# Adaptive-norm transformer block with convolution, attention and product-key expert layer

A Trainium2 kernel in raw Bass, and a series of changes to it. Each change is traced through the code, then its result is given.

Weights stream as units through a ring of four `stage` slots: SP loads unit n once `w_split` reaches n - 3, the scalar engine rounds it into `w_hi` (`w_round`), the pool or the vector engine subtracts to form `w_lo` (`w_split`), and PE multiplies both (`w_used`). Units 0 to 67 are the block's own projections, units 68 to 195 the expert slabs read from `u_d`, and units 196 to 323 those read from `v_d`; the pool splits units 54 to 109. For the first 384 tokens PE computes all 128 slabs densely, and the vector engine weights their results with what is stored in `g_d`. For the last 128 tokens the pool gathers one row per pick into four `rows` buffers (`row_in`), the vector engine reduces each against `htok` (`dot_ok`), and that count lets the pool refill the buffer. Before and between the first of these dots the vector engine runs four `indices` passes: the first gives the pool its row numbers (`idx_ok`), and the results of the other three PE transposes (`ijt_ok`) and the scalar engine copies out (`ijt_cp`).

## The inputs

The reference program's inputs, by name, type and shape:

~~~text
x: float32 [1, 512, 1024]
c: float32 [1, 1024]
w_ada: float32 [1, 1024, 6144]
b_ada: float32 [1, 6144]
norm1_g: float32 [1, 1024]
norm2_g: float32 [1, 1024]
w_in: float32 [1, 1024, 4608]
conv_dw: float32 [1, 31, 512]
conv_b: float32 [1, 512]
conv_ln_g: float32 [1, 512]
conv_ln_b: float32 [1, 512]
w_conv_out: float32 [1, 512, 1024]
q_norm_g: float32 [1, 64]
k_norm_g: float32 [1, 64]
rel_bias: float32 [1, 8, 257]
w_attn_out: float32 [1, 512, 1024]
w_out: float32 [1, 1024, 1024]
peer_wq: float32 [1, 1024, 2048]
peer_keys: float32 [1, 8, 2, 128, 128]
peer_u: float32 [1, 16384, 1024]
peer_v: float32 [1, 16384, 1024]
~~~

## The kernel

This version passes the check below. Parts that the changes do not touch are left out, as marked.

~~~python
from contextlib import ExitStack
import numpy as np
import concourse.bass as bass
from concourse import mybir
ACT = mybir.ActivationFunctionType
ALU = mybir.AluOpType
AX = mybir.AxisListType
F32 = mybir.dt.float32
F32R = mybir.dt.float32r
U32 = mybir.dt.uint32
P = 128
T = 512
D = 1024
DC = D // P
TT = T // P
EPS = 1e-6
HEADS = 8
HD = 64
CHUNK = 64
TAPS = 31
CC = 4
PH = 8
TOPK = 16
NKEY = 128
LOWEST = -3.0e38
MASKED = -1e30
RING = 4
COL = {}
# ... lines 29 to 33 left out
PAR_COLS = _at
GLU0, QK0, V0, MIX0 = 0, 8, 16, 20
MIX = []
for _m in range(DC):
    MIX += [("gate", _m, 0), ("gate", _m, 1)]
    if _m == 1:
        MIX += [("out", 0), ("out", 1)]
    if _m > 1:
        MIX += [("out", _m)]
WOUT0 = MIX0 + len(MIX)
WQ0 = WOUT0 + DC
FRONT = WQ0 + 2 * PH
SLABS = NKEY
VBASE = FRONT + SLABS
UNITS = VBASE + SLABS
TB = 32
SC = 5
LAG = 3
ND = T - P
DT = ND // P
GT = DT
PICKS = PH * TOPK
EXP_SLAB = 19
LIST_SLABS = (27, 32, 37)
G_FIRST = 40
G_UNITS = 8
G_TURNS = ND // (2 * TB)
G_LAST = G_FIRST + G_TURNS * G_UNITS
POOL_FIRST, POOL_LAST = WQ0 + 2, FRONT + G_FIRST + 2
assert LIST_SLABS[-1] + 1 < G_FIRST and G_LAST < SLABS
EARLY_DOTS = 16
EARLY_SLAB = 24
EARLY_TURNS = 3
G_DOTS = 12
DOTS_A = EARLY_DOTS + G_TURNS * G_DOTS
LATE_TURNS = (SLABS - 4 - G_LAST) // 4
assert DOTS_A + 4 * (LATE_TURNS + 1) == PICKS
ACT_HOTS = (1, 3, 4, 6, 7)
C_RING = 8
C_LEAD = 3
ADA = 6 * DC
ADA_FIRST = 2 * DC
def block_program(nc, w_front, w_ada, c_d, par_d, const_d, selt_d, x_d, toep_d, keys_d, u_d, v_d, u_rows_d, g_d, a_d, x2_d, out_d):
    ctx = ExitStack()
    with ctx:
        def sb(name, shape, dt=F32):
            return ctx.enter_context(nc.sbuf_tensor("sb_" + name, shape, dt))
        def sem(name):
            return ctx.enter_context(nc.semaphore(name))
        w_hi = sb("w_hi", [P, RING, 1024], F32R)
        w_lo = sb("w_lo", [P, RING, 1024], F32R)
        act_hi = sb("act_hi", [P, DC, T], F32R)
        act_lo = sb("act_lo", [P, DC, T], F32R)
        mix_hi = sb("mix_hi", [P, DC, T], F32R)
        mix_lo = sb("mix_lo", [P, DC, T], F32R)
# ... lines 89 to 104 left out
        def col(name, i=0, n=1):
            return par[:, COL[name][0] + i:COL[name][0] + i + n]
        def at(off, shape):
            n = int(np.prod(shape))
            v = scr[:, off:off + n]
            if len(shape) == 2:
                return v.rearrange("p (a b) -> p a b", b=shape[1])
            if len(shape) == 3:
                return v.rearrange("p (a b c) -> p a b c", b=shape[1], c=shape[2])
            return v
        vtok = at(0, [TT, 512])
        y = at(2048, [CC, T])
        U_W = TAPS - 1 + T
# ... lines 118 to 133 left out
        IJW = 3
        wf = wide[:, :, :].rearrange("p a b -> p (a b)")
        def wat(off, n):
            return wf[:, off:off + n]
# ... lines 138 to 166 left out
        bank = [ctx.enter_context(nc.psum_tensor(f"bank{b}", [P, 512], F32)) for b in range(8)]
        SB = bank[0:4]
        STAT, XB = bank[1], (bank[2], bank[3])
        UB = bank[4:8]
# ... lines 171 to 243 left out
        row_in = [sem(f"row_in{i}") for i in range(4)]
        dot_ok = sem("dot_ok")
        d4_ok = sem("d4_ok")
        g3_ok = sem("g3_ok")
# ... lines 248 to 252 left out
        def sums_read(n):
            if n < QK0:
                return (sig_ok if n % 2 == 0 else u_ok), n // 2 + 1
            if n < V0:
                return sq_ok, DC + n - QK0 + 1
            if n < MIX0:
                return v_ok, n - V0 + 1
            if n < WOUT0:
                kind = MIX[n - MIX0]
                return (m_ok, kind[1] + 1) if kind[0] == "out" else (sig_ok, CC + 2 * kind[1] + kind[2] + 1)
            return (x2_ok, n - WOUT0 + 1) if n < WQ0 else (qf_ok, n - WQ0 + 1)
        block = ctx.enter_context(nc.Block())
        @block.sync
        def _(sp):
            sp.dma_start(x[:, :, :], x_d.rearrange("c p t -> p c t")).then_inc(x_in, 16)
            def load(n, slot, src):
                if not isinstance(n, int) or n >= RING:
                    sp.wait_ge(w_split, n - RING + 1)
                return sp.dma_start(stage[:, slot, :], src.rearrange("a p n -> p (a n)"))
            def load_ada(n, k):
                if not isinstance(n, int) or n >= 4:
                    sp.wait_ge(ada_used, n - 3)
                src = w_ada[n:n + 1] if isinstance(n, int) else w_ada[bass.ds(n, 1)]
                sp.dma_start(ada[:, k, :], src.rearrange("a p n -> p (a n)")).then_inc(ada_in[k], 16)
            for n in range(4):
                load_ada(n, n)
            with sp.Fori(1, 3) as turn:
                for k in range(4):
                    load_ada(turn * 4 + k, k)
            for n in range(RING):
                slot = n
                load(n, slot, w_front[n:n + 1]).then_inc(w_in[slot], 16)
            for n in range(12, ADA_FIRST):
                load_ada(n, n % 4)
            with sp.Fori(1, FRONT // RING) as turn:
                for slot in range(RING):
                    load(turn * RING + slot, slot, w_front[bass.ds(turn * RING + slot, 1)]).then_inc(w_in[slot], 16)
            with sp.Fori(0, SLABS // RING) as turn:
                for slot in range(RING):
                    load(turn * RING + (FRONT + slot), slot, u_d[bass.ds(turn * RING + slot, 1)]).then_inc(w_in[slot], 16)
            def slab_load(k, s, first=False):
                if not first:
                    sp.wait_ge(c_mul, k * 4 - 4)
                for i in range(2):
                    sp.wait_ge(a_out[i], k * 32 + 32)
                sp.dma_start(gtile[:, s, :, :, :].rearrange("p b j t -> p b (j t)"),
                             g_d[:, :, bass.ds(k * 4 * TB, 4 * TB)].rearrange("b p n -> p b n")
                             ).then_inc(gt_in[s], 16)
                sp.dma_start(atile[:, s, :, :], a_d[bass.ds(k * 4, 4)].rearrange("a p t -> p a t")
                             ).then_inc(at_in[s], 16)
# ... lines 303 to 305 left out
            def v_loads(half, s):
                for slot in range(RING):
                    load(half * RING + (VBASE + slot), slot, v_d[bass.ds(half * RING + slot, 1)]).then_inc(w_in[slot], 16)
                if s is not None:
                    slab_load(half + 1, s)
            v_loads(0, None)
            slab_load(1, 1, True)
            with sp.Fori(0, SLABS // RING // 2 - 1) as tt2:
                v_loads(tt2 * 2 + 1, 0)
                v_loads(tt2 * 2 + 2, 1)
            v_loads(SLABS // RING - 1, None)
            sp.dma_start(wide[:, :, :], x2_d.rearrange("c p t -> p c t")).then_inc(x2_in, 16)
            for m in range(DC):
# ... lines 319 to 323 left out
        def _(pool):
            nc.gpsimd.memset(u[:, :, 0:TAPS - 1], 0.0).then_inc(msk_ok, 1)
            for h in range(HEADS):
                if h >= 2:
                    pool.wait_ge(sb_ok, TT * (h - 1))
                pool.dma_start(toep[:, h % 2, :], toep_d[:, h, :]).then_inc(toep_in[h % 2], 16)
                pool.wait_ge(toep_in[h % 2], 16 * (h // 2 + 1))
                nc.gpsimd.memset(toep[0:CHUNK, h % 2, T - CHUNK:T], MASKED).then_inc(msk_ok, 1)
            pool.wait_ge(o_ok, HEADS)
            for n in range(ADA_FIRST, ADA):
                if n >= ADA_FIRST + 2:
                    pool.wait_ge(ada_used, n - 1)
                pool.dma_start(ada2[:, n % 2, :], w_ada[n]).then_inc(ada2_in[n % 2], 16)
            pool.wait_ge(m_ok, DC)
            pool.dma_start(keys[:, :, :], keys_d).then_inc(keys_in, 16)
            def split_unit(n, slot):
                pool.wait_ge(w_round, n + 1)
                if isinstance(n, int):
                    pool.wait_ge(w_split, n)
                else:
                    pool.nop(nofuse=True)
                nc.gpsimd.tensor_tensor(w_lo[:, slot, :], stage[:, slot, :], w_hi[:, slot, :].bitcast(F32),
                                        ALU.subtract).then_inc(w_split, 1)
            for n in range(POOL_FIRST, WQ0 + 4):
                split_unit(n, n % RING)
            pool.wait_ge(a_pre, 2 * DC)
            pool.dma_start(x2_d.rearrange("c p t -> p c t"), x[:, :, :]).then_inc(x2_out, 16)
            with pool.Fori(WQ0 // RING + 1, (FRONT + EARLY_SLAB) // RING) as turn:
                for slot in range(RING):
                    split_unit(turn * RING + slot, slot)
            pool.wait_ge(x2_out, 16)
            pool.wait_ge(idx_ok, 1)
            def gather(which, k, b, table):
                nc.gpsimd.tensor_copy(idxc[:, b:b + 1], idx3[:, which, bass.ds(k, 1)]).then_inc(col_ok, 1)
                pool.wait_ge(col_ok, k + (which * PICKS + 1))
                pool.nop(nofuse=True)
                pool.indirect_dma_start(rows[:, b, :], None, table,
                                        bass.IndirectOffsetOnAxis(ap=idxc[:, b:b + 1], axis=0)
                                        ).then_inc(row_in[b], 16)
            for b in range(4):
                split_unit(FRONT + EARLY_SLAB + b, b)
                gather(0, b, b, u_rows_d)
            def u_gather(t, b):
                pool.wait_ge(dot_ok, t * 4 + (b - 3))
                gather(0, t * 4 + b, b, u_rows_d)
            with pool.Fori(1, EARLY_TURNS) as t:
                for b in range(4):
                    split_unit(t * 4 + (FRONT + EARLY_SLAB + b), b)
                    u_gather(t, b)
            for n in range(FRONT + EARLY_SLAB + 4 * EARLY_TURNS, POOL_LAST - 2):
                split_unit(n, n % RING)
            for b in range(4):
                u_gather(EARLY_TURNS, b)
                if b % 2:
                    split_unit(POOL_LAST - 2 + b // 2, (POOL_LAST - 2 + b // 2) % RING)
            with pool.Fori(EARLY_TURNS + 1, PICKS // 4) as t:
                for b in range(4):
                    u_gather(t, b)
            v_rows_d = v_d.rearrange("j i d -> (j i) d")
            for b in range(4):
                pool.wait_ge(dot_ok, PICKS - 3 + b)
                gather(1, b, b, v_rows_d)
            def late_gathers(t):
                for b in range(4):
                    pool.wait_ge(acc_ok, t * 4 + (b - 2))
                    gather(1, t * 4 + b, b, v_rows_d)
            with pool.Fori(1, PICKS // 4) as t:
                late_gathers(t)
        def round_unit(act, n, slot):
            act.wait_ge(w_in[slot], 16 * (n // RING + 1) if isinstance(n, int) else n[1])
            nn = n if isinstance(n, int) else n[0]
            if not isinstance(n, int) or n >= RING:
                act.wait_ge(w_used, nn - RING + 1)
            nc.scalar.activation(w_hi[:, slot, :], stage[:, slot, :], ACT.Copy).then_inc(w_round, 1)
        @block.scalar
        def _(act):
# ... lines 400 to 407 left out
            def square(src, used):
                nonlocal squares
                if used > 0:
                    act.wait_ge(sq_used, used)
                nc.scalar.activation(sq[:, squares % 2, :], src, ACT.Square).then_inc(sq_ok, 1)
                squares += 1
# ... lines 414 to 420 left out
            def act_round(m, done):
                nonlocal hi
                act.wait_ge(a_pre, done + m + 1)
                nc.scalar.activation(act_hi[:, m, :], tmp[:, m % 2, :], ACT.Copy).then_inc(a_hi, 1)
                hi += 1
# ... lines 426 to 453 left out
            for s in range(HEADS * TT + LAG + 1):
# ... lines 455 to 467 left out
                if 0 <= r < HEADS * TT:
                    h, q = divmod(r, TT)
                    if h >= 2:
                        act.wait_ge(o_ok, h - 1)
# ... lines 472 to 487 left out
            def mix_evac(n):
                kind = MIX[n - MIX0]
                if kind[0] == "gate":
                    _, m, br = kind
                    act.wait_ge(w_used, n + 1)
                    if m >= 2:
                        act.wait_ge(m_ok, m - 1)
                    nc.scalar.activation(gate[:, 2 * (m % 2) + br, :], UB[n % 4][:, :], ACT.Sigmoid).then_inc(sig_ok, 1)
# ... lines 496 to 513 left out
            def merged_round(m):
                nonlocal hi
                if m == 0:
                    act.wait_ge(w_used, WOUT0 - 1)
                act.wait_ge(m_ok, m + 1)
                nc.scalar.activation(act_hi[:, m, :], wide[:, m, :], ACT.Copy).then_inc(a_hi, 1)
                hi += 1
            for m in range(DC):
                merged_round(m)
            for n in range(WOUT0, WQ0):
                m = n - WOUT0 - 1
                if m >= 0:
# ... lines 526 to 537 left out
            def wq_evac(c):
                n = WQ0 + c
                act.wait_ge(w_used, n + 1)
                if c >= 2:
                    act.wait_ge(ks_ok, c - 1)
                nc.scalar.activation(qf[:, c % 2, :], UB[n % 4][:, :], ACT.Copy).then_inc(qf_ok, 1)
            def ks_evac(c):
                act.wait_ge(ks_ok, c + 1)
                nc.scalar.activation(scores[:, :, c, :], XB[c % 2][:, :].rearrange("p (t k) -> p t k", t=TT),
                                     ACT.Copy).then_inc(sc_ok, 1)
            for c in range(2 * PH):
                if c >= 1:
                    wq_evac(c - 1)
                round_unit(act, WQ0 + c + 3, (WQ0 + c + 3) % RING)
                if c >= 2:
                    ks_evac(c - 2)
            wq_evac(2 * PH - 1)
            ks_evac(2 * PH - 2)
            ks_evac(2 * PH - 1)
            def slab(t, per, b, first=False):
                q = t * per + b
                if not first:
                    k = (b - 1) % 4
                    act.wait_ge(w_used, q + FRONT)
                    if not isinstance(q, int) or q >= 3:
                        act.wait_ge(a_out[k % 2], (t * (per // 2) + (b - 1) // 2) * 16)
                    nc.scalar.activation(ga[:, k % 2, :], UB[k][:, 0:ND], ACT.Gelu).then_inc(ge_ok, 1)
                turns = t * (per // 4) + (FRONT // RING + 1 + (b + 3) // 4)
                round_unit(act, (q + (FRONT + 3), turns * 16), (b + 3) % RING)
                if not first:
                    act.wait_ge(ge_ok, q)
                    src, dst = ga[:, k % 2, :], a_d[bass.ds(q - 1, 1)].rearrange("a p t -> p (a t)")
                    act.dma_start(dst, src).then_inc(a_out[k % 2], 16)
            for q in range(G_FIRST):
                slab(0, 4, q, q == 0)
                if q == EXP_SLAB:
                    for tt in range(TT):
                        act.wait_ge(tk_ok, tt + 1)
                        v = top[:, tt, :, :].rearrange("p h k -> p (h k)")
                        nc.scalar.activation(v, v, ACT.Exp).then_inc(te_ok, 1)
                if q - 1 in LIST_SLABS:
                    tt = LIST_SLABS.index(q - 1)
                    act.wait_ge(ijt_ok, tt + 1)
                    for c in range(3):
                        nc.scalar.activation(ijt[:, c, tt * P:(tt + 1) * P], XB[tt % 2][:, c * P:(c + 1) * P],
                                             ACT.Copy, scale=-1.0 if c == 1 else 1.0).then_inc(ijt_cp, 1)
            def g_turn(it, first):
                n_hot = len(ACT_HOTS)
                for b in range(G_UNITS):
                    for c0 in range(0, n_hot, 2):
                        some = range(c0, min(c0 + 2, n_hot))
                        for c in some:
                            if not (first and b == 0):
                                act.wait_ge(g_ok, it * (2 * TB // 4) + (2 * b + ACT_HOTS[c] // 4 - 1))
                            jcol = ijt[:, 1, bass.ds(it * (2 * TB) + (8 * b + ACT_HOTS[c]), 1)]
                            if not (first and b == 0 and c < 2):
                                act.wait_ge(hotw_ok, it * (n_hot * G_UNITS) + (b * n_hot + c - 1))
                            nc.scalar.activation(zsq[:, (b * n_hot + c) % 2, :], iota, ACT.Square, bias=jcol
                                                 ).then_inc(z_ok, 1)
                        for c in some:
                            wcol = ijt[:, 2, bass.ds(it * (2 * TB) + (8 * b + ACT_HOTS[c]), 1)]
                            act.wait_ge(z_ok, it * (n_hot * G_UNITS) + (b * n_hot + c + 1))
                            nc.scalar.activation(hot[:, ACT_HOTS[c], 1, :], zsq[:, (b * n_hot + c) % 2, :], ACT.Relu,
                                                 scale=-4.0, bias=wcol).then_inc(hotw_ok, 1)
                    slab(it, G_UNITS, G_FIRST + b)
                    for j in (2 * b, 2 * b + 1):
                        s, o = divmod(4 * j, TB)
                        if o == 0 and not first:
                            act.wait_ge(gw_out[s], it * 16)
                        act.wait_ge(g_ok, it * (2 * TB // 4) + (j + 1))
                        nc.scalar.activation(gb[:, s, :, o:o + 4].rearrange("p j t -> p t j"),
                                             bank[j % 4][:, :].rearrange("p (t j) -> p t j", t=4),
                                             ACT.Copy).then_inc(g_cp, 1)
                        if o == TB - 4:
                            act.wait_ge(g_cp, it * (2 * TB // 4) + (j + 1))
                            act.dma_start(g_d[bass.ds(it * 2 + s, 1)].rearrange("a p n -> p (a n)"),
                                          gb[:, s, :, :].rearrange("p j t -> p (j t)")).then_inc(gw_out[s], 16)
            g_turn(0, True)
            with act.Fori(1, G_TURNS) as it:
                g_turn(it, False)
            with act.Fori(G_LAST // 4, SLABS // 4 - 1) as turn:
                for b in range(4):
                    slab(turn, 4, b)
            def coefficients(r, b):
                act.wait_ge(c_mul, r + 1)
                act.wait_ge(w_used, r + (VBASE - C_RING + 1))
                nc.scalar.activation(mix_hi[:, b % C_RING, 0:ND], cf[:, b % 2, :], ACT.Copy).then_inc(c_hi, 1)
            for b in range(4):
                slab(SLABS // 4 - 1, 4, b)
                if b:
                    coefficients(b - 1, b - 1)
                if b == 2:
                    act.wait_ge(d4_ok, PICKS // 4)
                    nc.scalar.activation(g3, dots, ACT.Gelu).then_inc(g3_ok, 1)
            def v_turn(t, last):
                for b in range(C_RING):
                    r = t * C_RING + b
                    if isinstance(t, int) and r == 0:
                        slab_end()
                    if not (last and b + 3 >= C_RING):
                        turns = t * 2 + (VBASE // RING + 1 + (b + 3) // 4)
                        round_unit(act, (r + (VBASE + 3), turns * 16), (b + 3) % RING)
                    if not (last and b + C_LEAD >= C_RING):
                        coefficients(r + C_LEAD, b + C_LEAD)
            def slab_end():
                act.wait_ge(w_used, VBASE)
                act.wait_ge(a_out[1], 16 * (SLABS // 2 - 1))
                nc.scalar.activation(ga[:, 1, :], UB[3][:, 0:ND], ACT.Gelu).then_inc(ge_ok, 1)
                act.wait_ge(ge_ok, SLABS)
                act.dma_start(a_d[SLABS - 1], ga[:, 1, :]).then_inc(a_out[1], 16)
            v_turn(0, False)
            with act.Fori(1, SLABS // C_RING - 1) as t:
                v_turn(t, False)
            v_turn(SLABS // C_RING - 1, True)
        @block.vector
        def _(dve):
            count = {"step": 0}
            def link(ins):
                count["step"] += 1
                ins.then_inc(step, 1)
                dve.wait_ge(step, count["step"])
            def mark(ins):
                count["step"] += 1
                ins.then_inc(step, 1)
                return count["step"]
            def split_unit(n, slot):
                dve.wait_ge(w_round, n + 1)
                nc.vector.tensor_tensor(w_lo[:, slot, :], stage[:, slot, :], w_hi[:, slot, :].bitcast(F32),
                                        ALU.subtract).then_inc(w_split, 1)
            lo = 0
            def lo_part(dst, src, hi_ap):
                nonlocal lo
                dve.wait_ge(a_hi, lo + 1)
                nc.vector.tensor_tensor(dst, src, hi_ap.bitcast(F32), ALU.subtract).then_inc(a_lo, 1)
                lo += 1
            def ada_unit(n, src, by, arrived, value):
                dve.wait_ge(arrived, value)
                nc.vector.tensor_tensor_reduce(src, src, by, 1.0, 0.0, ALU.mult, ALU.add,
                                               mod[:, n:n + 1]).then_inc(ada_used, 1)
            def ada_rest(n):
                if n == ADA_FIRST:
                    dve.wait_ge(cond_ok, 2)
                ada_unit(n, ada2[:, n % 2, :], cond2, ada2_in[n % 2], 16 * ((n - ADA_FIRST) // 2 + 1))
            dve.wait_ge(par_in, 32)
            link(nc.vector.tensor_scalar(small[:, 40:41], col("qg"), HD ** -0.5, None, ALU.mult))
            def norm_scale(width):
                count["ms"] = count.get("ms", 0) + 1
                nc.vector.tensor_scalar(rstd, STAT[:, :], 1.0 / width, EPS, ALU.mult, ALU.add).then_inc(ms_ok, 1)
                dve.wait_ge(rt_ok, count["ms"])
                link(nc.vector.reciprocal(rstd, rstd))
            def modulated(a0, b0, w_first):
                for m in range(DC + 1):
# ... lines 690 to 697 left out
                    if m >= 1:
                        lo_part(act_lo[:, m - 1, :], tmp[:, (m - 1) % 2, :], act_hi[:, m - 1, :])
                    if m in (3, 5) and w_first is not None:
                        split_unit(w_first + (m - 3) // 2, (w_first + (m - 3) // 2) % RING)
            dve.wait_ge(cond_ok, 1)
# ... lines 703 to 760 left out
            def o_lo(pair):
                nonlocal lo
                dve.wait_ge(a_hi, lo + 1)
                nc.vector.tensor_tensor(mix_lo[:, CC + pair, :], UB[2 + pair % 2][:, :],
                                        mix_hi[:, CC + pair, :].bitcast(F32), ALU.subtract).then_inc(a_lo, 1)
                lo += 1
# ... lines 767 to 789 left out
            def merge(m):
                n = MIX0 + MIX.index(("out", m))
                dve.wait_ge(w_used, n + 1)
                dve.wait_ge(sig_ok, CC + 2 * m + 2)
                a = mark(nc.vector.tensor_tensor(gate[:, 2 * (m % 2), :], gate[:, 2 * (m % 2), :], UB[n % 4][:, :], ALU.mult))
                b = mark(nc.vector.tensor_tensor(gate[:, 2 * (m % 2) + 1, :], gate[:, 2 * (m % 2) + 1, :], XB[m % 2][:, :],
                                                 ALU.mult))
                dve.wait_ge(step, b)
                nc.vector.tensor_tensor(wide[:, m, :], gate[:, 2 * (m % 2), :], gate[:, 2 * (m % 2) + 1, :],
                                        ALU.add).then_inc(m_ok, 1)
# ... lines 800 to 816 left out
            for n in range(MIX0 + 3, WOUT0):
                split_unit(n + 2, (n + 2) % RING)
                ada_rest(ADA_FIRST + n - MIX0)
                if MIX[n - 1 - MIX0][0] == "out":
# ... lines 821 to 830 left out
            link(nc.vector.tensor_tensor(small[:, 16:24], small[:, 16:24], col("g2", 0, DC), ALU.mult))
            for n in range(WOUT0, WQ0 + 1):
                if n < WQ0:
                    split_unit(n + 2, (n + 2) % RING)
                    ada_rest(ADA_FIRST + n - MIX0)
                m = n - 1 - WOUT0
# ... lines 837 to 846 left out
            def topk(tt, h):
                if h == 0 and tt == 0:
                    dve.wait_ge(a_lo, lo)
                dve.wait_ge(sc_ok, 2 * h + 2)
# ... lines 851 to 886 left out
            eq4 = hot16.rearrange("p (h k r) -> p h k r", h=PH, k=TOPK)
            def indices(at_, tt, part):
                pv = pos[:, tt, :, :].rearrange("p h k -> p (h k)")
                if part == 0:
                    mark(nc.vector.tensor_scalar(ranku[:, 0, :], pv, 4, None, ALU.logical_shift_right))
                    mark(nc.vector.tensor_scalar(ranku[:, 1, :], pv, 15, None, ALU.bitwise_and))
                    link(nc.vector.tensor_copy(sif, si[:, tt, :, :].rearrange("p c k -> p (c k)")))
                    link(nc.vector.tensor_copy(rank[:, :, :], ranku[:, :, :]))
                    if at_ >= 2:
                        dve.wait_ge(ijt_ok, at_ - 1)
                if part < 2:
                    link(nc.vector.tensor_tensor(eq, rank[:, part, :].rearrange("p (c o) -> p c o", o=1).to_broadcast(
                        [P, P, TOPK]), iota16.rearrange("p (o r) -> p o r", o=1).to_broadcast([P, P, TOPK]),
                        ALU.is_equal))
                if part < 2:
                    six = sif.rearrange("p (h two r) -> p h two r", h=PH, two=2)[:, :, part:part + 1, :]
                    link(nc.vector.tensor_tensor(eq4, eq4, six.to_broadcast([P, PH, TOPK, TOPK]), ALU.mult))
                    link(nc.vector.tensor_reduce(ijw[:, part, :], eq, AX.X, ALU.add))
                if part == 2:
                    dve.wait_ge(te_ok, TT)
                    e = top[:, tt, :, :]
                    link(nc.vector.tensor_reduce(small[:, 64:72], e, AX.X, ALU.add))
                    link(nc.vector.reciprocal(small[:, 72:80], small[:, 64:72]))
                    nc.vector.tensor_tensor(ijw[:, 2, :].rearrange("p (h k) -> p h k", h=PH), e,
                                            small[:, 72:80].rearrange("p (h o) -> p h o", o=1).to_broadcast(
                                                [P, PH, TOPK]), ALU.mult).then_inc(ijw_ok, 1)
                    dve.wait_ge(ijw_ok, at_ + 1)
                    if tt == GT:
                        mark(nc.vector.scalar_tensor_tensor(out=idx3[:, 0, :], in0=ijw[:, 0, :], scalar=float(NKEY),
                                                            in1=ijw[:, 1, :], op0=ALU.mult, op1=ALU.add))
                        mark(nc.vector.scalar_tensor_tensor(out=idx3[:, 1, :], in0=ijw[:, 1, :], scalar=float(NKEY),
                                                            in1=ijw[:, 0, :], op0=ALU.mult, op1=ALU.add))
                        link(nc.vector.tensor_copy(w3, ijw[:, 2, :]))
                        nc.vector.memset(small[:, 61:62], 0.0).then_inc(idx_ok, 1)
            def dot(k4, b):
                dve.wait_ge(row_in[b], (k4 + 1) * 16)
                nc.vector.tensor_tensor_reduce(rows[:, b, :], rows[:, b, :], htok[:, :], 1.0, 0.0, ALU.mult, ALU.add,
                                               dot4[:, b:b + 1]).then_inc(dot_ok, 1)
                if b == 3:
                    dve.wait_ge(dot_ok, k4 * 4 + 4)
                    nc.vector.tensor_copy(dots[:, bass.ds(k4 * 4, 4)], dot4).then_inc(d4_ok, 1)
                    dve.wait_ge(d4_ok, k4 + 1)
            for at_ in range(TT):
                for part in range(3):
                    indices(at_, (GT + at_) % TT, part)
                if at_ == 1:
                    dve.wait_ge(ht_cp, 2)
                for k4 in {1: (0,), 2: (1,), 3: (2, 3)}.get(at_, ()):
                    for b in range(4):
                        dot(k4, b)
            dve.wait_ge(ijt_cp, 3 * DT)
            dve.wait_ge(w_split, POOL_LAST)
            def g_turn(it, first):
                for b in range(G_UNITS):
                    split_unit(it * G_UNITS + (FRONT + G_FIRST + b + 2), (b + 2) % RING)
                    for t in range(8 * b, 8 * b + 8):
                        if t % 4 == 0 and not (first and t < 8):
                            dve.wait_ge(g_ok, it * (2 * TB // 4) + (t // 4 - 1))
                        icol, jcol, wcol = (ijt[:, c, bass.ds(it * (2 * TB) + t, 1)] for c in range(3))
                        nc.vector.tensor_scalar(hot[:, t % 8, 0, :], iota, icol, None, ALU.is_equal).then_inc(hot_ok, 1)
                        if t % 8 not in ACT_HOTS:
                            nc.vector.tensor_scalar(hot[:, t % 8, 1, :], niota, jcol, wcol, ALU.is_equal, ALU.mult
                                                    ).then_inc(hot_ok, 1)
                        if t % 16 in (3, 7, 11):
                            d = t // 16 * 3 + t % 16 // 4
                            dot(it * (G_DOTS // 4) + (EARLY_DOTS // 4 + d // 4), d % 4)
            g_turn(0, True)
            with dve.Fori(1, G_TURNS) as it:
                g_turn(it, False)
            for b in range(4):
                split_unit(FRONT + G_LAST + b + 2, (b + 2) % RING)
                for d in (2 * b, 2 * b + 1):
                    dot(DOTS_A // 4 + d // 4, d % 4)
            with dve.Fori(1, LATE_TURNS) as turn:
                for b in range(4):
                    split_unit(turn * 4 + (FRONT + G_LAST + b + 2), (b + 2) % RING)
                    dot(turn + (DOTS_A // 4 + 1), b)
            def multiply(r, t, b):
                s = b // 4 % 2
                if b % 4 == 0:
                    dve.wait_ge(gt_in[s], (t + (b // 8 + 1)) * 16)
                    dve.wait_ge(at_in[s], (t + (b // 8 + 1)) * 16)
                if not isinstance(r, int) or r >= 2:
                    dve.wait_ge(c_lo, r - 1)
                nc.vector.tensor_tensor(cf[:, b % 2, :].rearrange("p (b t) -> p b t", t=TB),
                                        atile[:, s, b % 4, :].rearrange("p (b t) -> p b t", t=TB),
                                        gtile[:, s, :, b % 4, :], ALU.mult).then_inc(c_mul, 1)
            def coef_lo(r, b):
                dve.wait_ge(c_hi, r + 1)
                nc.vector.tensor_tensor(mix_lo[:, b % C_RING, 0:ND], cf[:, b % 2, :],
                                        mix_hi[:, b % C_RING, 0:ND].bitcast(F32), ALU.subtract).then_inc(c_lo, 1)
            for b in range(4):
                if b:
                    multiply(b - 1, 0, b - 1)
                split_unit(VBASE - 4 + b + 2, (b + 2) % RING)
                if b:
                    coef_lo(b - 1, b - 1)
            nc.vector.memset(acc, 0.0).then_inc(acc_ok, 1)
            dve.wait_ge(g3_ok, 1)
            link(nc.vector.tensor_tensor(w3, w3, g3, ALU.mult))
            def v_turn(t, last):
                for b in range(C_RING):
                    r = t * C_RING + b
                    more = not (last and b + C_LEAD >= C_RING)
                    if more:
                        multiply(r + C_LEAD, t, b + C_LEAD)
                    if not (last and b + 2 >= C_RING):
                        split_unit(r + (VBASE + 2), (b + 2) % RING)
                    if more:
                        coef_lo(r + C_LEAD, b + C_LEAD)
                    dve.wait_ge(row_in[b % 4], (t * 2 + (PICKS // 4 + b // 4 + 1)) * 16)
                    dve.wait_ge(acc_ok, r + 1)
                    nc.vector.scalar_tensor_tensor(out=acc, in0=rows[:, b % 4, :], scalar=w3[:, bass.ds(r, 1)],
                                                   in1=acc, op0=ALU.mult, op1=ALU.add).then_inc(acc_ok, 1)
            v_turn(0, False)
            with dve.Fori(1, SLABS // C_RING - 1) as t:
                v_turn(t, False)
            v_turn(SLABS // C_RING - 1, True)
            dve.wait_ge(x2_in, 16)
            for m in range(DC):
# ... lines 1007 to 1013 left out
        def _(pe):
            sums = 0
            def sum_squares(m, n, lhs=None, out=None):
                nonlocal sums
                pe.wait_ge(sq_ok, sums + 1)
                nc.tensor.matmul(STAT[:, :] if out is None else out, ones if lhs is None else lhs,
                                 sq[:, sums % 2, :], start=(m == 0), stop=(m == n - 1)).then_inc(sq_used, 1)
                sums += 1
            def product(out, slot, dcs, rhs_hi, rhs_lo, col0=0):
                for i, dc in enumerate(dcs):
                    w = slice(col0 + dc * P, col0 + (dc + 1) * P)
                    nc.tensor.matmul(out, w_hi[:, slot, w], rhs_hi[:, dc, :], start=(i == 0), stop=False)
                    nc.tensor.matmul(out, w_hi[:, slot, w], rhs_lo[:, dc, :], start=False, stop=False)
                    last = nc.tensor.matmul(out, w_lo[:, slot, w], rhs_hi[:, dc, :], start=False,
                                            stop=(i == len(dcs) - 1))
                return last
# ... lines 1030 to 1076 left out
            for s in range(HEADS * TT + LAG + 1):
                if s < HEADS * TT:
                    h, q = divmod(s, TT)
                    base = HD * (h % 2)
                    n = (q + 1) * P
# ... lines 1082 to 1093 left out
                r = s - LAG - 1
                if r >= 0 and r % TT == TT - 1:
                    h = r // TT
                    pair = h // 2
                    if pair >= 2 and h % 2 == 0:
                        pe.wait_ge(a_lo, DC + pair - 1)
                    pe.wait_ge(pt_ok, r + 1)
# ... lines 1101 to 1108 left out
            def mix_unit(n):
                kind = MIX[n - MIX0]
                if kind[0] == "gate":
                    if n - MIX0 < 4 and n % 4 >= 2:
                        pe.wait_ge(a_lo, DC + CC)
                    unit(n, act_hi, act_lo)
# ... lines 1115 to 1134 left out
            merged_lo = DC + 2 * CC
            for n in range(WOUT0, WQ0):
                unit(n, act_hi, act_lo, merged_lo if n == WOUT0 else None)
                if n > WOUT0:
# ... lines 1139 to 1155 left out
            for c in range(2 * PH):
                n = WQ0 + c
                unit(n, act_hi, act_lo, h2_lo if c == 0 else None)
                if c == 0:
                    pe.wait_ge(keys_in, 16)
                if c >= 1:
                    key_scores(c - 1)
            key_scores(2 * PH - 1)
            pe.wait_ge(sc_ok, 2 * PH)
            def slab(t, per, b):
                q = t * per + b
                pe.wait_ge(w_split, q + (FRONT + 1))
                if isinstance(q, int) and q < 4:
                    pe.wait_ge(*sums_read(FRONT - 4 + q))
                else:
                    pe.wait_ge(ge_ok, q - 3)
                product(UB[b % 4][:, 0:ND], b % RING, range(DC), act_hi[:, :, 0:ND], act_lo[:, :, 0:ND]
                        ).then_inc(w_used, 1)
            for q in range(4):
                slab(0, 4, q)
            with pe.Fori(1, EARLY_SLAB // 4) as turn:
                for b in range(4):
                    slab(turn, 4, b)
            for q in range(EARLY_SLAB, G_FIRST):
                slab(0, 4, q)
                if q in LIST_SLABS:
                    tt = LIST_SLABS.index(q)
                    pe.wait_ge(ijw_ok, tt + 2)
                    if tt >= 2:
                        pe.wait_ge(ijt_cp, 3 * (tt - 1))
                    for c in range(3):
                        last = nc.tensor.transpose(XB[tt % 2][:, c * P:(c + 1) * P], ijw[:, c, :], ident)
                    last.then_inc(ijt_ok, 1)
            pe.wait_ge(ijt_cp, 3 * DT)
            def g_turn(it, first):
                for b in range(G_UNITS):
                    slab(it, G_UNITS, G_FIRST + b)
                    for t in range(8 * b, 8 * b + 8):
                        j = t // 4
                        if t % 4 == 0 and not (first and j < 4):
                            pe.wait_ge(g_cp, it * (2 * TB // 4) + (j - 3))
                        on_act = sum(x % 8 in ACT_HOTS for x in range(t + 1))
                        if t % 8 in ACT_HOTS:
                            pe.wait_ge(hotw_ok, it * (len(ACT_HOTS) * G_UNITS) + on_act)
                        pe.wait_ge(hot_ok, it * ((16 - len(ACT_HOTS)) * G_UNITS) + (2 * (t + 1) - on_act))
                        last = nc.tensor.matmul(bank[j % 4][:, (t % 4) * P:(t % 4 + 1) * P], hot[:, t % 8, 0, :],
                                                hot[:, t % 8, 1, :], start=True, stop=True)
                        if t % 4 == 3:
                            last.then_inc(g_ok, 1)
            g_turn(0, True)
            with pe.Fori(1, G_TURNS) as it:
                g_turn(it, False)
            with pe.Fori(G_LAST // 4, SLABS // 4) as turn:
                for b in range(4):
                    slab(turn, 4, b)
            pe.wait_ge(g_cp, ND // 4)
            def v_slab(r, b, first=False, final=False):
                pe.wait_ge(w_split, r + (VBASE + 1))
                pe.wait_ge(c_lo, r + 1)
                for m in range(DC):
                    if first and m >= 4:
                        pe.wait_ge(ge_ok, SLABS - 7 + m)
                    w = slice(m * P, (m + 1) * P)
                    slot, c = b % RING, b % C_RING
# ... lines 1220 to 1223 left out
            for b in range(C_RING):
                v_slab(b, b, first=(b == 0))
            with pe.Fori(1, SLABS // C_RING - 1) as t:
                for b in range(C_RING):
                    v_slab(t * C_RING + b, b)
            for b in range(C_RING):
                v_slab(SLABS - C_RING + b, b, final=(b == C_RING - 1))
            pe.wait_ge(acc_ok, PICKS + 1)
            for m in range(DC):
                nc.tensor.transpose(bank[m][:, ND:T], acc[:, m * P:(m + 1) * P], ident).then_inc(t3_ok, 1)
def layouts(i):
    f = lambda a: np.ascontiguousarray(np.asarray(a))
    def units(w):
        k, n = w.shape
        return w.reshape(k // P, P, n // P, P).transpose(2, 1, 0, 3).reshape(n // P, P, k)
    def cols(v):
        return np.asarray(v).reshape(-1, P).T
# ... lines 1241 to 1251 left out
    par = np.concatenate([cols(w["b_ada"][0]), cols(w["norm1_g"][0]), cols(w["norm2_g"][0]), dw,
                          cols(w["conv_b"][0]), cols(w["conv_ln_g"][0]), cols(w["conv_ln_b"][0]),
                          np.tile(w["q_norm_g"][0], 2)[:, None], np.tile(w["k_norm_g"][0], 2)[:, None]], axis=1)
# ... lines 1255 to 1277 left out
def kernel(**inputs):
    import concourse.bacc as bacc
    from concourse.bass_utils import run_bass_kernel_spmd
    arrays = layouts(inputs)
    nc = bacc.Bacc("TRN2", target_bir_lowering=False, num_devices=1)
    aps = [nc.dram_tensor(f"{k}_dram", a.shape, F32, kind="ExternalInput").ap() for k, a in arrays.items()]
    g_d = nc.dram_tensor("g_scratch", (ND // TB, P, NKEY * TB), F32, kind="Internal").ap()
    a_d = nc.dram_tensor("a_scratch", (SLABS, P, ND), F32, kind="Internal").ap()
    x2_d = nc.dram_tensor("x2_scratch", (DC, P, T), F32, kind="Internal").ap()
    out_d = nc.dram_tensor("out_dram", (DC, P, T), F32, kind="ExternalOutput").ap()
# ... lines 1288 to 1291 left out
~~~

## The check

Each version is built for the chip and then run in the instruction-level simulator with its race detector on. The run must end, and the outputs must be finite and agree with the reference within bounds. A version can fail by a data race (a PSUM bank conflict among them), a semaphore race, a deadlock, NaN or inf, wrong values, a read of memory that it has not written, or a refusal by the build. The simulator fills memory that was never written with NaN and refuses most reads of bytes that still belong to an earlier tile.

## Change 1, to the kernel above

~~~diff
--- before.py
+++ after.py
@@ -368,15 +368,11 @@
                 gather(0, t * 4 + b, b, u_rows_d)
             with pool.Fori(1, EARLY_TURNS) as t:
                 for b in range(4):
-                    split_unit(t * 4 + (FRONT + EARLY_SLAB + b), b)
+                    split_unit(t * 4 + (FRONT + EARLY_SLAB - 4 + b), b)
                     u_gather(t, b)
-            for n in range(FRONT + EARLY_SLAB + 4 * EARLY_TURNS, POOL_LAST - 2):
+            for n in range(FRONT + EARLY_SLAB + 4 * EARLY_TURNS - 4, POOL_LAST):
                 split_unit(n, n % RING)
-            for b in range(4):
-                u_gather(EARLY_TURNS, b)
-                if b % 2:
-                    split_unit(POOL_LAST - 2 + b // 2, (POOL_LAST - 2 + b // 2) % RING)
-            with pool.Fori(EARLY_TURNS + 1, PICKS // 4) as t:
+            with pool.Fori(EARLY_TURNS, PICKS // 4) as t:
                 for b in range(4):
                     u_gather(t, b)
             v_rows_d = v_d.rearrange("j i d -> (j i) d")
~~~

The change lowers the units split in the pool's EARLY_TURNS loop by four, runs the following split loop up to POOL_LAST, and moves gather group EARLY_TURNS into the last loop. Two things are to be checked: whether the pool calls split_unit exactly once for each unit below POOL_LAST, so that w_split counts units, and whether those splits never wait on a dot whose row is gathered after them.

`FRONT + EARLY_SLAB` is 68 + 24 = 92 and `POOL_LAST` is 110. The block before the loop still runs `split_unit(FRONT + EARLY_SLAB + b, b)`, units 92 to 95. The loop now computes `t * 4` + 88 + b: units 92 to 95 for t = 1 and 96 to 99 for t = 2. The next range covers 100 to 109. Units 92 to 95 are therefore split twice, and `w_split` no longer counts units.

The first split of unit 92 brings `w_split` to 93. That is what `sp.wait_ge(w_split, n - RING + 1)` asks before unit 96 is loaded into `stage` slot 0. The second split of 92 waits only for `w_round` at 93, already reached, which stands on `w_in[0]` at 384; unit 96 raises it to 400.

For the dots, `u_gather(1, b)` waits for `dot_ok` 1 to 4 and `u_gather(2, b)` for 5 to 8, rows gathered earlier; group 3 follows all splits. No circle forms, but the repeated split reads slot 0 unordered against the load of unit 96.

Verdict: it fails with a data race.

Result: the version failed with a data race.

~~~text
RaceCondition: Single-core race (core 0)
READ(sb_stage) without proper synchronization with prior op WRITE(sb_stage) that updates w_in0 to 400, but this READ only waited on w_in0 >= 384. The prior op is SDMA packets on HWDGE queue of SP (qSPDynamicHW) engines 0,1,2,3,4,5,6,7,8,9,10,11,12,13,14,15 (#113 on engine 0).
Prior Instruction I-173 :  SP DMACopy out=[dt.float32@sb_stage_set:[[4096, 128], [1, 1024]], R64[SP_bcreg0_lo:SP_bcreg0_hi]] in=[dt.float32@u_dram_set:R[SP_tmp_171][[1024, 128], [1, 1024]], R64[SP_bcreg0_lo:SP_bcreg0_hi]] queue=qSPDynamicHW mode=Copy oob_is_err=True cce_op=AluOpType.bypass single_packet=False ant_dge_precooked=True  update:S[w_in0]+=16
[cut]
~~~

## Change 2, to the kernel above

~~~diff
--- before.py
+++ after.py
@@ -53,21 +53,20 @@
 DT = ND // P
 GT = DT
 PICKS = PH * TOPK
-EXP_SLAB = 19
-LIST_SLABS = (27, 32, 37)
+TOPK_UNITS = 20
+MAP_UNITS = 4 * TT
 G_FIRST = 40
 G_UNITS = 8
 G_TURNS = ND // (2 * TB)
 G_LAST = G_FIRST + G_TURNS * G_UNITS
 POOL_FIRST, POOL_LAST = WQ0 + 2, FRONT + G_FIRST + 2
-assert LIST_SLABS[-1] + 1 < G_FIRST and G_LAST < SLABS
-EARLY_DOTS = 16
+assert TOPK_UNITS + MAP_UNITS < G_FIRST and G_LAST < SLABS
+EARLY_DOTS = 20
 EARLY_SLAB = 24
-EARLY_TURNS = 3
+EARLY_TURNS = 4
 G_DOTS = 12
 DOTS_A = EARLY_DOTS + G_TURNS * G_DOTS
-LATE_TURNS = (SLABS - 4 - G_LAST) // 4
-assert DOTS_A + 4 * (LATE_TURNS + 1) == PICKS
+assert DOTS_A <= PICKS <= DOTS_A + SLABS - 4 - G_LAST
 ACT_HOTS = (1, 3, 4, 6, 7)
 C_RING = 8
 C_LEAD = 3
@@ -361,22 +360,17 @@
                                         bass.IndirectOffsetOnAxis(ap=idxc[:, b:b + 1], axis=0)
                                         ).then_inc(row_in[b], 16)
             for b in range(4):
-                split_unit(FRONT + EARLY_SLAB + b, b)
                 gather(0, b, b, u_rows_d)
             def u_gather(t, b):
                 pool.wait_ge(dot_ok, t * 4 + (b - 3))
                 gather(0, t * 4 + b, b, u_rows_d)
             with pool.Fori(1, EARLY_TURNS) as t:
                 for b in range(4):
-                    split_unit(t * 4 + (FRONT + EARLY_SLAB + b), b)
+                    split_unit(t * 4 + (FRONT + EARLY_SLAB - 4 + b), b)
                     u_gather(t, b)
-            for n in range(FRONT + EARLY_SLAB + 4 * EARLY_TURNS, POOL_LAST - 2):
+            for n in range(FRONT + EARLY_SLAB + 4 * EARLY_TURNS - 4, POOL_LAST):
                 split_unit(n, n % RING)
-            for b in range(4):
-                u_gather(EARLY_TURNS, b)
-                if b % 2:
-                    split_unit(POOL_LAST - 2 + b // 2, (POOL_LAST - 2 + b // 2) % RING)
-            with pool.Fori(EARLY_TURNS + 1, PICKS // 4) as t:
+            with pool.Fori(EARLY_TURNS, PICKS // 4) as t:
                 for b in range(4):
                     u_gather(t, b)
             v_rows_d = v_d.rearrange("j i d -> (j i) d")
@@ -568,15 +562,17 @@
                     act.wait_ge(ge_ok, q)
                     src, dst = ga[:, k % 2, :], a_d[bass.ds(q - 1, 1)].rearrange("a p t -> p (a t)")
                     act.dma_start(dst, src).then_inc(a_out[k % 2], 16)
-            for q in range(G_FIRST):
+            for q in range(TOPK_UNITS):
                 slab(0, 4, q, q == 0)
-                if q == EXP_SLAB:
+            for q in range(TOPK_UNITS, G_FIRST):
+                slab(0, 4, q)
+                if q == TOPK_UNITS + 1:
                     for tt in range(TT):
                         act.wait_ge(tk_ok, tt + 1)
                         v = top[:, tt, :, :].rearrange("p h k -> p (h k)")
                         nc.scalar.activation(v, v, ACT.Exp).then_inc(te_ok, 1)
-                if q - 1 in LIST_SLABS:
-                    tt = LIST_SLABS.index(q - 1)
+                tt, at_unit = divmod(q - TOPK_UNITS - 9, 4)
+                if at_unit == 0 and 0 <= tt < DT:
                     act.wait_ge(ijt_ok, tt + 1)
                     for c in range(3):
                         nc.scalar.activation(ijt[:, c, tt * P:(tt + 1) * P], XB[tt % 2][:, c * P:(c + 1) * P],
@@ -931,7 +927,7 @@
                     indices(at_, (GT + at_) % TT, part)
                 if at_ == 1:
                     dve.wait_ge(ht_cp, 2)
-                for k4 in {1: (0,), 2: (1,), 3: (2, 3)}.get(at_, ()):
+                for k4 in {1: (0, 1), 2: (2,), 3: (3, 4)}.get(at_, ()):
                     for b in range(4):
                         dot(k4, b)
             dve.wait_ge(ijt_cp, 3 * DT)
@@ -953,14 +949,12 @@
             g_turn(0, True)
             with dve.Fori(1, G_TURNS) as it:
                 g_turn(it, False)
-            for b in range(4):
-                split_unit(FRONT + G_LAST + b + 2, (b + 2) % RING)
-                for d in (2 * b, 2 * b + 1):
-                    dot(DOTS_A // 4 + d // 4, d % 4)
-            with dve.Fori(1, LATE_TURNS) as turn:
+            with dve.Fori(0, (PICKS - DOTS_A) // 4) as turn:
                 for b in range(4):
                     split_unit(turn * 4 + (FRONT + G_LAST + b + 2), (b + 2) % RING)
-                    dot(turn + (DOTS_A // 4 + 1), b)
+                    dot(turn + DOTS_A // 4, b)
+            for q in range(G_LAST + PICKS - DOTS_A, SLABS - 4):
+                split_unit(FRONT + q + 2, (q + 2) % RING)
             def multiply(r, t, b):
                 s = b // 4 % 2
                 if b % 4 == 0:
@@ -975,6 +969,10 @@
                 dve.wait_ge(c_hi, r + 1)
                 nc.vector.tensor_tensor(mix_lo[:, b % C_RING, 0:ND], cf[:, b % 2, :],
                                         mix_hi[:, b % C_RING, 0:ND].bitcast(F32), ALU.subtract).then_inc(c_lo, 1)
+            for b in range(4):
+                split_unit(VBASE - 8 + b + 2, (b + 2) % RING)
+                for d in (2 * b, 2 * b + 1):
+                    dot(PICKS // 4 - 2 + d // 4, d % 4)
             for b in range(4):
                 if b:
                     multiply(b - 1, 0, b - 1)
@@ -1173,13 +1171,13 @@
                         ).then_inc(w_used, 1)
             for q in range(4):
                 slab(0, 4, q)
-            with pe.Fori(1, EARLY_SLAB // 4) as turn:
+            with pe.Fori(1, (TOPK_UNITS + 4) // 4) as turn:
                 for b in range(4):
                     slab(turn, 4, b)
-            for q in range(EARLY_SLAB, G_FIRST):
+            for q in range(TOPK_UNITS + 4, G_FIRST):
                 slab(0, 4, q)
-                if q in LIST_SLABS:
-                    tt = LIST_SLABS.index(q)
+                tt, at_unit = divmod(q - TOPK_UNITS - 8, 4)
+                if at_unit == 0 and 0 <= tt < DT:
                     pe.wait_ge(ijw_ok, tt + 2)
                     if tt >= 2:
                         pe.wait_ge(ijt_cp, 3 * (tt - 1))
~~~

The change sets the schedule by TOPK_UNITS, does twenty early dots, splits all pool units before gather group four, and re-cuts the vector's late dots. Two things are to be checked: whether the vector's late loop and the block at VBASE - 8 together run each split_unit and dot once, and whether the early dots can get their rows without a wait cycle through w_split and ijt_ok.

`DOTS_A` is 20 + 72 = 92, so `dve.Fori(0, (PICKS - DOTS_A) // 4)` makes nine trips. They split 158 to 193 and run dot groups 23 to 31; the range after them is range(124, 124), empty. The block at `VBASE - 8` starts at 196 - 8 + 2 = 190: it splits 190 to 193 again and repeats groups 30 and 31.

The loop's split of unit 190 sets `w_split` to 191, the value SP awaits before loading unit 194 into `stage` slot 2. The repeated split of 190 waits only for `w_round` at 191, long reached, which covers `w_in[2]` at 768 and not the 784 of unit 194. The vector reads slot 2 while that load is unordered against it. The repeated dots are also wrong, since `dot` overwrites `rows` with its product, but this split precedes them.

For the early dots, the pass waiting for `ijt_ok` 1 needs slab 28, unit 96, split after gathers that need only `dot_ok` 4; `ijt_ok` 2 needs unit 100, after `dot_ok` 8. Groups 0 and 1 precede the former pass and no circle forms; the `stage` race decides.

Verdict: it fails with a data race.

Result: the version failed with a data race.

~~~text
RaceCondition: Single-core race (core 0)
READ(sb_stage) without proper synchronization with prior op WRITE(sb_stage) that updates w_in2 to 784, but this READ only waited on w_in2 >= 768. The prior op is SDMA packets on HWDGE queue of SP (qSPDynamicHW) engines 0,1,2,3,4,5,6,7,8,9,10,11,12,13,14,15 (#211 on engine 0).
Prior Instruction I-193 :  SP DMACopy out=[dt.float32@sb_stage_set+2048:[[4096, 128], [1, 1024]], R64[SP_bcreg0_lo:SP_bcreg0_hi]] in=[dt.float32@u_dram_set:R[SP_tmp_191][[1024, 128], [1, 1024]], R64[SP_bcreg0_lo:SP_bcreg0_hi]] queue=qSPDynamicHW mode=Copy oob_is_err=True cce_op=AluOpType.bypass single_packet=False ant_dge_precooked=True  update:S[w_in2]+=16
[cut]
~~~

## Change 3, to the kernel above

~~~diff
--- before.py
+++ after.py
@@ -53,21 +53,20 @@
 DT = ND // P
 GT = DT
 PICKS = PH * TOPK
-EXP_SLAB = 19
-LIST_SLABS = (27, 32, 37)
+TOPK_UNITS = 20
+MAP_UNITS = 4 * TT
 G_FIRST = 40
 G_UNITS = 8
 G_TURNS = ND // (2 * TB)
 G_LAST = G_FIRST + G_TURNS * G_UNITS
 POOL_FIRST, POOL_LAST = WQ0 + 2, FRONT + G_FIRST + 2
-assert LIST_SLABS[-1] + 1 < G_FIRST and G_LAST < SLABS
-EARLY_DOTS = 16
+assert TOPK_UNITS + MAP_UNITS < G_FIRST and G_LAST < SLABS
+EARLY_DOTS = 20
 EARLY_SLAB = 24
-EARLY_TURNS = 3
 G_DOTS = 12
 DOTS_A = EARLY_DOTS + G_TURNS * G_DOTS
-LATE_TURNS = (SLABS - 4 - G_LAST) // 4
-assert DOTS_A + 4 * (LATE_TURNS + 1) == PICKS
+assert EARLY_SLAB + EARLY_DOTS - 4 == G_FIRST
+assert DOTS_A <= PICKS <= DOTS_A + SLABS - 4 - G_LAST
 ACT_HOTS = (1, 3, 4, 6, 7)
 C_RING = 8
 C_LEAD = 3
@@ -361,22 +360,19 @@
                                         bass.IndirectOffsetOnAxis(ap=idxc[:, b:b + 1], axis=0)
                                         ).then_inc(row_in[b], 16)
             for b in range(4):
-                split_unit(FRONT + EARLY_SLAB + b, b)
                 gather(0, b, b, u_rows_d)
             def u_gather(t, b):
                 pool.wait_ge(dot_ok, t * 4 + (b - 3))
                 gather(0, t * 4 + b, b, u_rows_d)
-            with pool.Fori(1, EARLY_TURNS) as t:
+            with pool.Fori(1, EARLY_DOTS // 4) as t:
                 for b in range(4):
-                    split_unit(t * 4 + (FRONT + EARLY_SLAB + b), b)
+                    split_unit(t * 4 + (FRONT + EARLY_SLAB - 4 + b), b)
                     u_gather(t, b)
-            for n in range(FRONT + EARLY_SLAB + 4 * EARLY_TURNS, POOL_LAST - 2):
-                split_unit(n, n % RING)
             for b in range(4):
-                u_gather(EARLY_TURNS, b)
-                if b % 2:
+                if b % 2 == 0:
                     split_unit(POOL_LAST - 2 + b // 2, (POOL_LAST - 2 + b // 2) % RING)
-            with pool.Fori(EARLY_TURNS + 1, PICKS // 4) as t:
+                u_gather(EARLY_DOTS // 4, b)
+            with pool.Fori(EARLY_DOTS // 4 + 1, PICKS // 4) as t:
                 for b in range(4):
                     u_gather(t, b)
             v_rows_d = v_d.rearrange("j i d -> (j i) d")
@@ -568,15 +564,17 @@
                     act.wait_ge(ge_ok, q)
                     src, dst = ga[:, k % 2, :], a_d[bass.ds(q - 1, 1)].rearrange("a p t -> p (a t)")
                     act.dma_start(dst, src).then_inc(a_out[k % 2], 16)
-            for q in range(G_FIRST):
+            for q in range(TOPK_UNITS):
                 slab(0, 4, q, q == 0)
-                if q == EXP_SLAB:
+            for q in range(TOPK_UNITS, G_FIRST):
+                slab(0, 4, q)
+                if q == TOPK_UNITS + 1:
                     for tt in range(TT):
                         act.wait_ge(tk_ok, tt + 1)
                         v = top[:, tt, :, :].rearrange("p h k -> p (h k)")
                         nc.scalar.activation(v, v, ACT.Exp).then_inc(te_ok, 1)
-                if q - 1 in LIST_SLABS:
-                    tt = LIST_SLABS.index(q - 1)
+                tt, at_unit = divmod(q - TOPK_UNITS - 9, 4)
+                if at_unit == 0 and 0 <= tt < DT:
                     act.wait_ge(ijt_ok, tt + 1)
                     for c in range(3):
                         nc.scalar.activation(ijt[:, c, tt * P:(tt + 1) * P], XB[tt % 2][:, c * P:(c + 1) * P],
@@ -929,11 +927,13 @@
             for at_ in range(TT):
                 for part in range(3):
                     indices(at_, (GT + at_) % TT, part)
-                if at_ == 1:
+                if at_ == 2:
                     dve.wait_ge(ht_cp, 2)
-                for k4 in {1: (0,), 2: (1,), 3: (2, 3)}.get(at_, ()):
                     for b in range(4):
-                        dot(k4, b)
+                        dot(0, b)
+            with dve.Fori(1, EARLY_DOTS // 4) as k4:
+                for b in range(4):
+                    dot(k4, b)
             dve.wait_ge(ijt_cp, 3 * DT)
             dve.wait_ge(w_split, POOL_LAST)
             def g_turn(it, first):
@@ -953,14 +953,12 @@
             g_turn(0, True)
             with dve.Fori(1, G_TURNS) as it:
                 g_turn(it, False)
-            for b in range(4):
-                split_unit(FRONT + G_LAST + b + 2, (b + 2) % RING)
-                for d in (2 * b, 2 * b + 1):
-                    dot(DOTS_A // 4 + d // 4, d % 4)
-            with dve.Fori(1, LATE_TURNS) as turn:
+            with dve.Fori(0, (PICKS - DOTS_A) // 4) as turn:
                 for b in range(4):
                     split_unit(turn * 4 + (FRONT + G_LAST + b + 2), (b + 2) % RING)
-                    dot(turn + (DOTS_A // 4 + 1), b)
+                    dot(turn + DOTS_A // 4, b)
+            for q in range(G_LAST + PICKS - DOTS_A, SLABS - 4):
+                split_unit(FRONT + q + 2, (q + 2) % RING)
             def multiply(r, t, b):
                 s = b // 4 % 2
                 if b % 4 == 0:
@@ -975,6 +973,10 @@
                 dve.wait_ge(c_hi, r + 1)
                 nc.vector.tensor_tensor(mix_lo[:, b % C_RING, 0:ND], cf[:, b % 2, :],
                                         mix_hi[:, b % C_RING, 0:ND].bitcast(F32), ALU.subtract).then_inc(c_lo, 1)
+            for b in range(4):
+                split_unit(VBASE - 8 + b + 2, (b + 2) % RING)
+                for d in (2 * b, 2 * b + 1):
+                    dot(PICKS // 4 - 2 + d // 4, d % 4)
             for b in range(4):
                 if b:
                     multiply(b - 1, 0, b - 1)
@@ -1173,13 +1175,13 @@
                         ).then_inc(w_used, 1)
             for q in range(4):
                 slab(0, 4, q)
-            with pe.Fori(1, EARLY_SLAB // 4) as turn:
+            with pe.Fori(1, (TOPK_UNITS + 4) // 4) as turn:
                 for b in range(4):
                     slab(turn, 4, b)
-            for q in range(EARLY_SLAB, G_FIRST):
+            for q in range(TOPK_UNITS + 4, G_FIRST):
                 slab(0, 4, q)
-                if q in LIST_SLABS:
-                    tt = LIST_SLABS.index(q)
+                tt, at_unit = divmod(q - TOPK_UNITS - 8, 4)
+                if at_unit == 0 and 0 <= tt < DT:
                     pe.wait_ge(ijw_ok, tt + 2)
                     if tt >= 2:
                         pe.wait_ge(ijt_cp, 3 * (tt - 1))
~~~

The change does twenty early dots, the first group after the third indices pass, interleaves pool splits with u_gather, and re-cuts the vector's late dots. Two things are to be checked: whether the splits PE needs to raise ijt_ok for that pass can run before dot(0, b) raises dot_ok, and whether the vector runs each split_unit and dot once before VBASE.

The pool splits up to unit 91 before its first gathers, so `w_split` stands at 92. The loop's first step splits unit 92, raising it to 93, and then `u_gather(1, 0)` waits for `dot_ok` at 1. On the vector, `dot(0, b)` now follows the pass with `at_` = 2, whose part 0 runs `dve.wait_ge(ijt_ok, at_ - 1)`, that is 1. PE raises `ijt_ok` first after slab 28, and slab q waits for `w_split` at q + 69.

Slab 24 passes with 93. Slab 25 needs 94, the pool's split of unit 93, which stands behind `u_gather(1, 0)`. So the pool waits for the vector's first dot, the vector for PE's first transposes, and PE for the pool's next split. No other engine splits units 93 to 96, and the circle is closed.

Later, nine late trips split 158 to 193 and run dot groups 23 to 31, and the block at `VBASE - 8` repeats units 190 to 193 and groups 30 and 31. That is a second fault, but the vector never gets past its third `indices` pass to reach it.

Verdict: it deadlocks.

Result: the version deadlocked.

~~~text
DeadlockException: Deadlock detected!
simulate(): machine quiescent with 11 timeline(s) still parked — deadlock:
  Core 0: PE waits for PL, PL waits for DVE, DVE waits for PE.
  The program has branches, so an instruction said to be still to come may never run.
  Core 0: PE is stuck at I-9722 (EventSemaphore, just before kernel.py:1027): w_split (Sem128) is 93 and must be >= 94. PL I-558 (TensorTensor, kernel.py:344) adds 1 on each pass of its loop, and PL is stuck in that loop at I-12046; 55 more instructions would add to it.
  Core 0: PL is stuck at I-12046 (FusedRegOps, just before kernel.py:356): dot_ok (Sem190) is 0 and must be >= 1. DVE I-12396 (ISA, kernel.py:921) would add 1, but comes 12 instructions after I-5605, where DVE is stuck; 43 more instructions would add to it.
[cut]
~~~

## Change 4, to the kernel above

~~~diff
--- before.py
+++ after.py
@@ -348,7 +348,7 @@
                 split_unit(n, n % RING)
             pool.wait_ge(a_pre, 2 * DC)
             pool.dma_start(x2_d.rearrange("c p t -> p c t"), x[:, :, :]).then_inc(x2_out, 16)
-            with pool.Fori(WQ0 // RING + 1, (FRONT + EARLY_SLAB) // RING) as turn:
+            with pool.Fori(WQ0 // RING + 1, POOL_LAST // RING - 1) as turn:
                 for slot in range(RING):
                     split_unit(turn * RING + slot, slot)
             pool.wait_ge(x2_out, 16)
@@ -361,24 +361,13 @@
                                         bass.IndirectOffsetOnAxis(ap=idxc[:, b:b + 1], axis=0)
                                         ).then_inc(row_in[b], 16)
             for b in range(4):
-                split_unit(FRONT + EARLY_SLAB + b, b)
                 gather(0, b, b, u_rows_d)
-            def u_gather(t, b):
-                pool.wait_ge(dot_ok, t * 4 + (b - 3))
-                gather(0, t * 4 + b, b, u_rows_d)
-            with pool.Fori(1, EARLY_TURNS) as t:
+            for n in range(POOL_LAST // RING * RING - RING, POOL_LAST):
+                split_unit(n, n % RING)
+            with pool.Fori(1, PICKS // 4) as t:
                 for b in range(4):
-                    split_unit(t * 4 + (FRONT + EARLY_SLAB + b), b)
-                    u_gather(t, b)
-            for n in range(FRONT + EARLY_SLAB + 4 * EARLY_TURNS, POOL_LAST - 2):
-                split_unit(n, n % RING)
-            for b in range(4):
-                u_gather(EARLY_TURNS, b)
-                if b % 2:
-                    split_unit(POOL_LAST - 2 + b // 2, (POOL_LAST - 2 + b // 2) % RING)
-            with pool.Fori(EARLY_TURNS + 1, PICKS // 4) as t:
-                for b in range(4):
-                    u_gather(t, b)
+                    pool.wait_ge(dot_ok, t * 4 + (b - 3))
+                    gather(0, t * 4 + b, b, u_rows_d)
             v_rows_d = v_d.rearrange("j i d -> (j i) d")
             for b in range(4):
                 pool.wait_ge(dot_ok, PICKS - 3 + b)
~~~

The change lets the pool split more units before the first gathers, split the rest up to POOL_LAST right after them, and run the other u_rows_d gathers in one loop. Two things are to be checked: whether the new ranges split each unit below POOL_LAST once and in order, and whether w_round can reach POOL_LAST without any dot whose row is gathered after those splits.

`POOL_LAST // RING` is 27. Units 54 and 55 are split first, the loop over turns 14 to 25 splits 56 to 103, and range(104, 110) splits 104 to 109 after the first four gathers. Each unit appears once and in order, and the vector's `g_turn` starts at 110.

Unit n is rounded by the scalar engine in slab n - 71, before that slab's copy-out of `ijt`. Unit 103 belongs to slab 32; of the waits for `ijt_ok` it stands behind only that for 1, in slab 28. That needs `ijw_ok` 2, given by the second `indices` pass before any dot. The pool then reaches gathers 0 to 3, whose `idx_ok` comes from the first pass.

Unit 109 belongs to slab 38, behind the wait for `ijt_ok` 2 in slab 33, hence `ijw_ok` 3 from the third pass. Between the second and third passes the only dots are those of group 0, whose gathers precede these splits, and the third pass itself waits only for `ijt_ok` 1 among the transposes. The wait for `ijt_ok` 3 comes after slab 38 has rounded 109. So `w_round` reaches 110 with group 1 still ungathered, and the remaining gathers each wait for the dot four before.

Verdict: it passes the check.

Result: the version passed the check.

## Change 5, to the kernel above

~~~diff
--- before.py
+++ after.py
@@ -931,7 +931,7 @@
                     indices(at_, (GT + at_) % TT, part)
                 if at_ == 1:
                     dve.wait_ge(ht_cp, 2)
-                for k4 in {1: (0,), 2: (1,), 3: (2, 3)}.get(at_, ()):
+                for k4 in {1: (0, 1), 2: (2,), 3: (3, 4)}.get(at_, ()):
                     for b in range(4):
                         dot(k4, b)
             dve.wait_ge(ijt_cp, 3 * DT)
~~~

The change makes the vector run five groups of early dots between and after the indices passes instead of four, leaving EARLY_DOTS and the pool as they were. Two things are to be checked: whether every dot group runs once, given where g_turn starts its own, and whether each early group's rows can be gathered, after the pool splits before them, without waiting on later vector work.

`EARLY_DOTS` is still 16, and `g_turn` calls `dot(it * (G_DOTS // 4) + (EARLY_DOTS // 4 + d // 4), d % 4)`. Its first call, at t = 3 of turn 0, is therefore `dot(4, 0)`. The dictionary now also runs group 4 after the last pass, so group 4 runs twice.

The early `dot(4, 0)` raises `dot_ok` to 17. `u_gather(5, 0)` waits for exactly 5 * 4 - 3 = 17, so the pool refills `rows[:, 0, :]` with group 5's row, which will bring `row_in[0]` to 96. The second `dot(4, 0)` waits for `row_in[0]` at 5 * 16 = 80, already met. The Trainium skill's page "DMA: Bandwidth & Descriptors" makes the full completion count the only sign that data has landed, so 80 says nothing of that gather.

For the early rows, group 1 needs `u_gather(1, b)`, waiting for `dot_ok` 1 to 4 from group 0 just before it. Of the dots, the gathers of groups 2 to 4 likewise wait only for the group before, and splits 96 to 109 need no later pass. Every early row arrives; the repeated dot reads and overwrites a buffer under a transfer that it has not waited for.

Verdict: it fails with a data race.

Result: the version failed with a data race.

~~~text
RaceCondition: Single-core race (core 0)
READ(sb_x) without proper synchronization with prior op WRITE(sb_x) that updates row_in0 to 96, but this READ only waited on row_in0 >= 80. The prior op is SDMA packets on SWDGE queue 0 (qPoolDynamic) engines 0,1,2,3,4,5,6,7,8,9,10,11,12,13,14,15 (#62 on engine 0).
Prior Instruction I-723 :  PL DMACopy out=[dt.float32@sb_x_set:[[4096, 128], [1, 1024]]] in=[dt.float32@u_rows_dram_set:[[1024, 16384], [1, 1024]], dt.uint32@sb_scr_set+13840:[[13952, 128], [1, 1]], R[Pool_last_index_721]] queue=qPoolDynamic mode=Copy oob_is_err=True cce_op=AluOpType.bypass single_packet=False ant_dge_precooked=False  update:S[row_in0]+=16
[cut]
~~~
